# A change to a kernel

A Trainium2 kernel in raw Bass. Each change is traced through the code before it is run; then its result is given, and at the end why.

## The inputs

From the reference program:

~~~python
D_MODEL = 1024
BATCH = 1
SEQ = 1024
DEPTH = 1
CHUNK = 64
Q_BLOCK = 2 * CHUNK
N_META = 16
HEAD_DIM = 64
MIX_WIDTH = D_MODEL
ATTN_WIDTH = MIX_WIDTH // 2
CONV_WIDTH = MIX_WIDTH - ATTN_WIDTH
N_ATTN_HEADS = ATTN_WIDTH // HEAD_DIM
N_MIX_GROUPS = MIX_WIDTH // HEAD_DIM
CONV_K = 3
SPLIT_SIZES = (ATTN_WIDTH, ATTN_WIDTH, ATTN_WIDTH, N_ATTN_HEADS, CONV_WIDTH, CONV_WIDTH, CONV_WIDTH)
IN_WIDTH = sum(SPLIT_SIZES)
N_GROUPS = 4
EXPERTS_PER_GROUP = 8
N_EXPERTS = N_GROUPS * EXPERTS_PER_GROUP
TOP_K = 2
D_EXPERT = D_MODEL // 2
MOE_BLOCK = 128
EPS = 1e-6
kernel_name = "hymba_fox_shortconv_hmoe_block"
_drawn_inputs = setup_inputs
def setup_inputs(seed: int = 0) -> dict:
    key = jax.random.key(seed)
    ks = jax.random.split(key, 20)
    f32 = jnp.float32
    nrm = lambda k, shape, scale: jax.random.normal(k, shape, f32) * scale
    return {
        'x': nrm(ks[0], (BATCH, SEQ, D_MODEL), 1.0),
        'meta_tokens': nrm(ks[1], (N_META, D_MODEL), 1.0),
        'attn_norm': 1.0 + nrm(ks[2], (DEPTH, D_MODEL), 0.02),
        'w_in': nrm(ks[3], (DEPTH, D_MODEL, IN_WIDTH), D_MODEL ** -0.5),
        'b_forget': jax.random.uniform(ks[4], (DEPTH, N_ATTN_HEADS), f32, 1.0, 4.0),
        'conv_w': nrm(ks[5], (DEPTH, CONV_K, CONV_WIDTH), CONV_K ** -0.5),
        'mix_norm': 1.0 + nrm(ks[6], (DEPTH, MIX_WIDTH), 0.02),
        'w_out': nrm(ks[7], (DEPTH, MIX_WIDTH, D_MODEL), MIX_WIDTH ** -0.5),
        'ffn_norm': 1.0 + nrm(ks[8], (DEPTH, D_MODEL), 0.02),
        'w_router_group': nrm(ks[9], (DEPTH, D_MODEL, N_GROUPS), D_MODEL ** -0.5),
        'b_router_group': nrm(ks[10], (DEPTH, N_GROUPS), 0.01),
        'w_router_expert': nrm(ks[11], (DEPTH, D_MODEL, N_EXPERTS), D_MODEL ** -0.5),
        'b_router_expert': nrm(ks[12], (DEPTH, N_EXPERTS), 0.01),
        'w_gate': nrm(ks[13], (DEPTH, N_EXPERTS, D_MODEL, D_EXPERT), D_MODEL ** -0.5),
        'w_up': nrm(ks[14], (DEPTH, N_EXPERTS, D_MODEL, D_EXPERT), D_MODEL ** -0.5),
        'w_down': nrm(ks[15], (DEPTH, N_EXPERTS, D_EXPERT, D_MODEL), D_EXPERT ** -0.5),
        'final_norm': 1.0 + nrm(ks[16], (D_MODEL,), 0.02),
    }
def setup_inputs(seed=0):
    import zlib
    import numpy as np
    out = dict(_drawn_inputs(seed))
    spreads = {}
    factors = {'ffn_norm': 3.03, 'b_router_group': 6.559, 'b_router_expert': 6.368, 'final_norm': 2.858}
    for name, (base, spread) in spreads.items():
        noise = np.random.default_rng([zlib.crc32(name.encode()), seed]).standard_normal(out[name].shape)
        drawn = base * np.exp(spread * noise) if base else spread * noise
        out[name] = __import__('jax').numpy.asarray(drawn.astype(out[name].dtype))
    for name, factor in factors.items():
        out[name] = (out[name] * factor).astype(out[name].dtype)
    return out
~~~

## The kernel

This version passes the check below. Parts that the changes do not touch are left out, as marked.

~~~python
import concourse.bass as bass
from concourse import mybir
from contextlib import ExitStack
F32 = mybir.dt.float32
F32R = mybir.dt.float32r
BF16 = mybir.dt.bfloat16
I32 = mybir.dt.int32
ACT = mybir.ActivationFunctionType
ALU = mybir.AluOpType
AX = mybir.AxisListType
P = 128
SEQ, META, D = 1024, 16, 1024
L = SEQ + META
NT = SEQ // P
KD = D // P
HEADS, HD = 8, 64
PAIRS = HEADS // 2
AW, CW = 512, 512
Q0, K0, V0, F0, X0, B0, C0 = 0, 512, 1024, 1536, 1544, 2056, 2568
NG, EPG, NE, DE = 4, 8, 32, 512
# ... lines 21 to 23 left out
BLK = 96
OVB = 2 * SEQ // BLK // 2 * 2 + 2
NBLK = NE + OVB
UNITS, UNIT = 6, 2048
NB_LESS = SEQ // BLK
BANK = 512
CH = 348
LP = 3 * CH
# ... lines 32 to 34 left out
        self.eng, self.sem, self.base, self.n, self.off = eng, sem, 0, 0, None
    def link(self, ins):
        ins.then_inc(self.sem, 1)
        self.n += 1
        self.eng.wait_ge(self.sem, self.base + self.n if self.off is None else self.off + (self.base + self.n))
# ... lines 40 to 47 left out
class Core:
    def __init__(self, nc, ctx):
        self.nc, self.ctx, self.scope, self.spent = nc, ctx, ctx, []
    def sem(self, name):
        sem = self.scope.enter_context(self.nc.semaphore(name))
        if self.scope is not self.ctx:
            self.spent.append(sem)
        return sem
    def sb(self, ctx, name, shape, dt):
        return ctx.enter_context(self.nc.sbuf_tensor(name, shape, dt))
    def ps(self, ctx, name, shape, dt=F32):
        return ctx.enter_context(self.nc.psum_tensor(name, shape, dt))
# ... lines 60 to 86 left out
def three_passes(nc, out, xh, xl, wh, wl, first, last):
    nc.tensor.matmul(out, xh, wh, start=first, stop=False)
    nc.tensor.matmul(out, xh, wl, start=False, stop=False)
    return nc.tensor.matmul(out, xl, wh, start=False, stop=last)
PASSES = 3 * KD
def project(nc, c, outs, wh, wl, cols, m=P, a=0, b=PASSES):
# ... lines 93 to 98 left out
def tile_groups(i):
    full = list(range(i + 1))
    groups = [full[a:a + 4] for a in range(0, i + 1, 4)]
    if i % 2:
        if len(groups[-1]) <= 2:
            groups[-1].append("meta")
# ... lines 105 to 111 stand in the diff
    NGR = before[-1]
    NPV = STEPS // 2
    TAPS = 3
    FT = CW // P
    assert FT == PAIRS
    WT = 6
    NEXT = WT
    cuts = [(0, 8, 12, 16, 20, PASSES)] + [(0, 5, 10, 15, 20, PASSES)] * 2
    filler = {5 * t + a: (3 + t, cuts[t][a], cuts[t][a + 1]) for t in range(3) for a in range(5)}
# ... lines 121 to 128 stand in the diff
        ident_r = c.sb(ctx, "a_ident_r", [P, P], F32R)
        mask_r = c.sb(ctx, "a_mask_r", [P, P], F32R)
# ... lines 131 to 144 left out
        cv = c.sb(ctx, "v_cv", [P, LP], F32)
        f_w, f_wh, f_wl = (c.sb(ctx, "f_" + n, [P, KD, HEADS], dt) for n, dt in (("w", F32), ("wh", F32R), ("wl", F32R)))
        f_bias = c.sb(ctx, "f_bias", [HEADS, 1], F32)
        f_y, f_mag, f_soft, f_log, f_cum, f_one = (b[0:HEADS, 0:L] for b in (u, cv, tp[0], o, tp[1], cb))
# ... lines 149 to 163 stand in the diff
        xt = [c.mx[:, s, :] for s in range(3)]
        zt = [c.mx[:, 3 + s, :] for s in range(3)]
        gain = c.mx[:, 6, :]
        ss, ms, rs = (c.sb(ctx, "n_" + n, [P, PIECES], F32) for n in ("ss", "ms", "rs"))
        ring = [pt[:], po[:], pj[:, 2 * BANK:3 * BANK]]
        N = {n: c.sem("n_" + n) for n in ("gain_in", "squared", "logged", "rooted", "scaled", "turned", "hi", "lo", "mixg_in")}
        x_in = [c.sem(f"n_x_in{s}") for s in range(3)]
# ... lines 171 to 173 left out
        def load_first_weights(sp, t):
            col = (Q0, K0)[t]
            sp.dma_start(raw[t][:], w_in[0, :, col:col + P].rearrange("(k p) n -> p k n", p=P)).then_inc(raw_in[t], 16)
# ... lines 177 to 200 left out
            return META + P * (i + 1)
# ... lines 202 to 207 stand in the diff
                def load(i, t):
                    sp.wait_ge(S["split_lo"], i * WT + (t + 1))
                    col = (Q0, K0, V0, X0, C0, B0, Q0 + P, K0 + P)[t]
                    sp.dma_start(raw[t % 2][:], w_in[0, :, bass.ds(i * P + col, P)].rearrange("(k p) n -> p k n", p=P)
                                 ).then_inc(raw_in[t % 2], 16)
# ... lines 213 to 217 left out
                sp.dma_start(f_bias[:], b_forget[0, :].rearrange("(p o) -> p o", o=1)).then_inc(F["w_in"], 16)
                for t in range(TAPS):
                    for f in range(FT):
                        sp.dma_start(taps[:, t * FT + f:t * FT + f + 1],
                                     conv_w[0, t, f * P:(f + 1) * P].rearrange("(p o) -> p o", o=1)).then_inc(S["taps_in"], 16)
# ... lines 223 to 228 left out
                def pair(i, final):
                    def bias(h):
                        sp.wait_ge(S["topped"], i * STEPS + (STEPS + NT * h))
# ... lines 232 to 235 left out
                    for t in range(3, WT):
                        load(i, t)
                    bias(1)
# ... lines 239 to 244 stand in the diff
            @block.gpsimd
            def _(pool):
                pool.wait_ge(S["blanks_made"], 7)
                rows = [c.xrows[r:r + HD, :] for r in range(0, (NE + 2) * BLK, HD)] + [c.yrows[r:r + HD, :] for r in range(NE * BLK, NBLK * BLK, HD)]
                for n, to in enumerate(rows):
                    if n % 5 == 0:
                        pool.wait_ge(S["projected"], 4 + n // 5)
                    pool.dma_start(to, kl[lower, 1, 0:D].bitcast(F32)).then_inc(c.rows_blanked, 16)
                pool.wait_ge(c.rows_blanked, 16 * len(rows))
            @block.scalar
            def _(act):
                nc.scalar.preload_act_table_set(LN_AND_EXP)
                nc.scalar.activation(ident_r[:], c.ident[:], ACT.Copy).then_inc(S["masks_made"], 1)
                nc.scalar.activation(mask_r[:], c.maskneg[:], ACT.Copy).then_inc(S["masks_made"], 1)
                def split_high(i, t):
                    act.wait_ge(raw_in[t % 2], i * (16 * WT // 2) + 16 * (t // 2 + 1))
# ... lines 261 to 297 left out
                def pair(i, final):
                    def split(t):
                        split_high(i, t)
                    def projected(t):
# ... lines 302 to 318 left out
                    act.wait_ge(S["mixed"], i + 1)
                    nc.scalar.activation(in_chunks(o[:]), by_chunk(pj[:]), ACT.Copy).then_inc(S["v_copied"], 1)
                    act.wait_ge(S["v_turned"], i + 1)
                    vt = s3[:, 0:SEQ].rearrange("p (t f) -> p t f", f=P)
                    for h in range(2):
                        f = own_half[h]
                        nc.scalar.activation(v2[:, 0:NT, h, f], vt[:, :, f], ACT.Copy)
                        last = nc.scalar.activation(v2[0:META, NT, h, f], s3[0:META, 2 * BANK + f.start:2 * BANK + f.stop],
# ... lines 327 to 332 stand in the diff
                            nc.scalar.activation(in_chunks(cv[:]), by_chunk(pj[:]), ACT.Copy).then_inc(S["x_copied"], 1)
                            split(5)
                        if s >= 3 and s % 2 == 1:
# ... lines 336 to 338 left out
                            nc.scalar.activation(half[g % 2][own_half[h], :],
                                                 po[other_half[h], 0:2 * P],
                                                 ACT.Copy).then_inc(S["half_copied"], 1)
                        if s == 0:
                            softmax(0)
                        if 1 <= s <= STEPS:
# ... lines 345 to 347 left out
                            for a, group in enumerate(GR[r]):
                                n = before[r] + a
                                act.wait_ge(S["turned"], i * NGR + (n + 1))
                                cols = slice((r % 2) * P, (r % 2) * P + P)
# ... lines 352 to 356 left out
                                if "meta" in group:
                                    at = len(tiles) * P
                                    ins = nc.scalar.activation(pth[0:META, NT, :], pt[0:META, at:at + 2 * P], ACT.Copy)
# ... lines 360 to 377 stand in the diff
                    for n, (a, b) in sides(final):
                        act.wait_ge(S["averaged"], i + (n + 1))
# ... lines 380 to 385 stand in the diff
            @block.vector
            def _(dve):
                chain = Chain(dve, S["own"])
                link = chain.link
                dve.sem_inc(S["split_lo"], 2)
                dve.sem_inc(S["topped"], STEPS)
                dve.sem_inc(S["o_added"], 1)
                def split_low(i, t):
                    dve.wait_ge(S["split_hi"], i * WT + (t + 1))
                    nc.vector.tensor_tensor(wl[t % 2][:], raw[t % 2][:], wh[t % 2][:].bitcast(F32),
                                            ALU.subtract).then_inc(S["split_lo"], 1)
                for blank in (kl[lower, 1, :], kl[upper, 0, :], v2[:, NT, :, :], pth[:, NT, :], ptl[:, NT, :]):
                    nc.vector.memset(blank.bitcast(F32), 0.0).then_inc(S["blanks_made"], 1)
                link(nc.vector.memset(f_one, 1.0))
                nc.vector.memset(c.zh[:, :, L:LP].bitcast(F32), 0.0).then_inc(S["blanks_made"], 1)
                nc.vector.memset(c.zl[:, :, L:LP].bitcast(F32), 0.0).then_inc(S["blanks_made"], 1)
# ... lines 402 to 416 left out
                nc.vector.tensor_tensor(f_wl[:], f_w[:], f_wh[:].bitcast(F32), ALU.subtract).then_inc(F["w_lo"], 1)
# ... lines 418 to 438 left out
                dve.sem_inc(S["mixed"], 1)
                dve.wait_ge(S["taps_in"], 16 * TAPS * FT)
                dve.wait_ge(N["mixg_in"], 16 * KD)
                def pair(i, final):
# ... lines 443 to 452 left out
                    for h in range(2):
                        f = own_half[h]
                        last = nc.vector.tensor_tensor(in_chunks(kl[f, h, :]), by_chunk(s3[f, :]),
# ... lines 456 to 460 left out
                    for h in range(2):
                        f, g = own_half[h], other_half[h]
                        nc.vector.tensor_tensor(v2[:, 0:NT, h, g], vt[:, :, f], v2[:, 0:NT, h, f].bitcast(F32),
                                                ALU.subtract)
                        last = nc.vector.tensor_tensor(v2[0:META, NT, h, g],
                                                       s3[0:META, 2 * BANK + f.start:2 * BANK + f.stop],
# ... lines 467 to 472 stand in the diff
                            if s % 2 == 0:
                                nc.vector.tensor_copy(meta_probs[:], tp[0][:, 0:META]).then_inc(S["meta_kept"], 1)
                        if s < STEPS:
                            h, w = s // NT, width(s % NT)
                            dve.wait_ge(S["scored"], i * STEPS + (s + 1))
# ... lines 478 to 481 left out
                            dve.sem_inc(S["passed"], 1)
# ... lines 483 to 493 left out
                        if 1 <= s <= STEPS:
                            r = s - 1
                            for a, group in enumerate(GR[r]):
                                n = before[r] + a
                                dve.wait_ge(S["pt_hi"], i * NGR + (n + 1))
                                cols = slice((r % 2) * P, (r % 2) * P + P)
                                tiles = [kt for kt in group if kt != "meta"]
                                if tiles:
                                    kt = slice(tiles[0], tiles[-1] + 1)
                                    ins = nc.vector.tensor_tensor(
                                        ptl[:, kt, cols], pt[:, 0:len(tiles) * P].rearrange("p (t q) -> p t q", q=P),
                                        pth[:, kt, cols].bitcast(F32), ALU.subtract)
                                if "meta" in group:
                                    at = len(tiles) * P
# ... lines 508 to 513 stand in the diff
                            dve.wait_ge(S["x_copied"], i + 1)
                            dve.wait_ge(S["projected"], i * WT + 7)
                            nc.vector.tensor_tensor(in_chunks(u[:]), in_chunks(cv[:]), by_chunk(pj[:]),
                                                    ALU.mult).then_inc(S["u_done"], 1)
                        if s in (10, 11, 12):
                            t = s - 10
                            src = u[:, META - (TAPS - 1) + t:META - (TAPS - 1) + t + SEQ]
                            w = taps[:, bass.ds(i + t * FT, 1)]
                            if t == 0:
                                dve.wait_ge(S["u_done"], i + 1)
# ... lines 524 to 529 left out
                        if s == STEPS - 2:
                            dve.wait_ge(S["projected"], i * WT + 8)
                            nc.vector.tensor_tensor(cv[:, 0:SEQ], cv[:, 0:SEQ], pj[:, 0:SEQ], ALU.mult).then_inc(S["gated"], 1)
                        if s == STEPS:
                            dve.wait_ge(S["probs"], i * STEPS + STEPS)
                            link(nc.vector.reciprocal(rden[:], den[:]))
                            dve.wait_ge(S["meta_kept"], i * NPV + NPV)
# ... lines 537 to 542 stand in the diff
                        return nc.vector.scalar_tensor_tensor(
                            out=c.mx[:, bass.ds(i + col, 1), a:b].rearrange("p o t -> p (o t)"), in0=value[:, a:b],
                            scalar=c.mixg[:, bass.ds(i + col, 1)], in1=root[:, a:b], op0=ALU.mult, op1=ALU.mult)
                    dve.wait_ge(S["spread"], i + 1)
                    dve.wait_ge(S["o_added"], i * NPV + (NPV + 1))
                    ins = nc.vector.tensor_tensor(o[:, 0:BANK], o[:, 0:BANK], s3[:, 2 * BANK:3 * BANK], ALU.mult)
                    if final:
# ... lines 550 to 559 stand in the diff
                chain.leave(PAIRS - 1)
                pair(PAIRS - 1, True)
            @block.tensor
            def _(pe):
                pe.sem_inc(S["projected"], 2)
                def scores(s):
                    h, q = s // NT, s % NT
                    ps, w = s3, width(q)
# ... lines 568 to 617 left out
                def pair(i, final):
# ... lines 619 to 630 left out
                    def fill(part):
                        if part:
                            t, a, b = part
# ... lines 634 to 639 stand in the diff
                    tile(i, 2)
                    for name in ("v_copied", "k_lo"):
# ... lines 642 to 644 left out
                    nc.tensor.transpose(s3[0:META, 2 * BANK:2 * BANK + P], o[:, 0:META], c.ident[:]).then_inc(S["v_turned"], 1)
                    for s in range(STEPS + 2):
# ... lines 647 to 650 left out
                        if s < STEPS:
                            if s >= 1:
                                pe.wait_ge(S["topped"], i * STEPS + (STEPS + s))
# ... lines 654 to 671 left out
                        if 1 <= s <= STEPS:
                            r = s - 1
                            pe.wait_ge(S["probs"], i * STEPS + (r + 1))
                            for a, group in enumerate(GR[r]):
# ... lines 676 to 679 left out
                                for kt in group:
# ... lines 681 to 687 left out
                                                                 tp[r % 2][:, META + kt * P:META + (kt + 1) * P],
                                                                 c.ident[:])
# ... lines 690 to 695 stand in the diff
                            for t in range(NT):
                                out = s3[:, 2 * BANK + t * P:2 * BANK + (t + 1) * P] if t < NT // 2 else \
# ... lines 698 to 703 stand in the diff
                            fill(parts[1])
                            fill(parts[2])
                        if s == STEPS:
                            pe.wait_ge(S["topped"], i * STEPS + (STEPS + STEPS))
                            pe.wait_ge(S["c_squared"], i + 1)
                            average(u, "c_averaged")
                    pe.wait_ge(S["c_ln"], i + 1)
# ... lines 711 to 729 stand in the diff
        gain = c.sb(ctx, "o_gain", [P, D], F32)
# ... lines 731 to 734 left out
        ss, ms, rs = (c.sb(ctx, "o_" + n, [P, NT], F32) for n in ("ss", "ms", "rs"))
# ... lines 736 to 742 left out
        masked = [f(f"masked{j}", [P, NE]) for j in range(2)]
        ed = f("ed", [P, NE])
        gexp = f("gexp", [P, NT, NG])
# ... lines 746 to 766 stand in the diff
            return buf[:].rearrange("q (k b l) -> q b l k", k=KD, b=KD)
# ... lines 768 to 783 stand in the diff
                for k in range(KD):
# ... lines 785 to 801 stand in the diff
            def _(pool):
                nc.gpsimd.iota(down4_i[:], pattern=[[-1, NG]], base=NG, channel_multiplier=0)
                nc.gpsimd.iota(down32_i[:], pattern=[[-BLK, NE]], base=NE * BLK, channel_multiplier=0)
                nc.gpsimd.iota(ints_i[:], pattern=[[1, NE]], base=0, channel_multiplier=0)
                nc.gpsimd.iota(limits_i[:], pattern=[[BLK, NB_LESS]], base=BLK, channel_multiplier=0)
                nc.gpsimd.iota(spare_i[:], pattern=[[2 * P, NT], [P, 2]], base=NE * BLK, channel_multiplier=1).then_inc(S["made"], 1)
                for sem in c.spent:
                    pool.sem_clear(sem)
# ... lines 810 to 817 left out
            def _(act):
                def mix_high(t):
                    if t >= 2:
                        act.wait_ge(S["multiplied"], 2 * t - 2)
                    nc.scalar.activation(mh[t % 2][:], mix_tile(t), ACT.Copy).then_inc(S["m_hi"], 1)
                def weigh(t):
                    act.wait_ge(S["marked"], t + 1)
# ... lines 825 to 836 stand in the diff
                    if t >= 2:
                        act.wait_ge(S["logits"], t - 1)
                    nc.scalar.activation(three(z2t[t % 2]), mix_tile(t), ACT.Square, accum_out=ss[:, at]).then_inc(S["squared"], 1)
                    act.wait_ge(S["squared"], t + 1)
                    nc.scalar.activation(ms[:, at], ss[:, at], ACT.Ln, scale=1.0 / D, bias=c.eps[:, 0:1]).then_inc(S["logged"], 1)
                    act.wait_ge(S["logged"], t + 1)
                    nc.scalar.activation(rs[:, at], ms[:, at], ACT.Exp, scale=-0.5).then_inc(S["rooted"], 1)
# ... lines 844 to 846 left out
                    nc.scalar.activation(z2t[t % 2][:], pz[:], ACT.Copy).then_inc(S["t_copied"], 1)
# ... lines 848 to 851 left out
            def _(dve):
                link = Chain(dve, S["own"]).link
                V = nc.vector
                def mix_low(t):
                    dve.wait_ge(S["m_hi"], t + 1)
                    V.tensor_tensor(ml[t % 2][:], mix_tile(t), mh[t % 2][:].bitcast(F32), ALU.subtract).then_inc(S["m_lo"], 1)
# ... lines 858 to 863 left out
                def mark(t):
# ... lines 865 to 885 left out
                    V.tensor_tensor(ediff[:, at], emax[1][:, at], emax[0][:, at], ALU.subtract).then_inc(S["marked"], 1)
                def place(t):
# ... lines 888 to 893 left out
                    link(V.scalar_tensor_tensor(out=slot[:], in0=r, scalar=TOP, in1=at_x[:, t, :], op0=ALU.add, op1=ALU.subtract))
                    link(V.tensor_scalar(late[:], r, BLK - 0.5, 2 * TOP, ALU.is_gt, ALU.mult))
# ... lines 896 to 907 stand in the diff
                    link(V.tensor_copy(as_float[:], ints[:]))
                link(V.memset(c.seen[:, 0, :], 0.0))
                residual(0, 0)
                for t in range(NT):
# ... lines 912 to 916 left out
                    dve.wait_ge(S["rooted"], t + 1)
# ... lines 918 to 937 left out
            def _(pe):
# ... lines 939 to 947 left out
                def products(t, b, ks):
                    for k in ks:
# ... lines 950 to 960 stand in the diff
                        pe.wait_ge(S["m_lo"], t + 2)
                        if t >= 1:
                            pe.wait_ge(S["h2_done"], 2 * t - 1)
# ... lines 964 to 970 left out
                    for k in range(KD):
                        pe.wait_ge(S["h2_done"], 2 * t + k // 4 + 1)
# ... lines 973 to 990 left out
def unit(raw, j, e, w_gate, w_up, w_down):
    n, w = (DE, (w_gate, w_up)[j // 2]) if j < 4 else (D, w_down)
    half = UNIT // n
    rows = w[0, bass.ds(e, 1), :, :].rearrange("o (p k) n -> p (o k) n", p=P)
    return raw[:].rearrange("p (k n) -> p k n", n=n), rows[:, (j % 2) * half:(j % 2 + 1) * half, :]
# ... lines 996 to 1008 stand in the diff
        hh = c.sb(ctx, tag + "_hh", [P, DE // P * BLK], F32R)
        hl = c.sb(ctx, tag + "_hl", [P, DE // P * BLK], F32R)
        ys = [c.sb(ctx, f"{tag}_ys{s}", [BLK, D], F32) for s in range(2)]
        pg = c.ps(ctx, tag + "_pg", [BLK, BANK])
        pu = c.ps(ctx, tag + "_pu", [BLK, BANK])
        px = c.ps(ctx, tag + "_px", [P, D])
# ... lines 1015 to 1025 stand in the diff
        block_i, block_f = f("block_i", [P, NB], I32), f("block_f", [P, NB])
        lane_i, lane = f("lane_i", [P, 1], I32), f("lane", [P, 1])
        pick = f("pick", [P, NT, NE])
# ... lines 1029 to 1039 left out
    S = {n: c.sem(f"{tag}_{n}") for n in ("w_hi", "w_lo", "unit_used", "x_turned", "x_hi", "x_lo",
                                          "silu_done", "h_done", "h_turned", "h_hi", "h_lo",
                                          "y_copied", "ids_ready", "counted", "made", "placed", "collected", "listed", "ended", "own", "passed")}
    raw_in = [c.sem(f"{tag}_raw_in{j}") for j in range(UNITS)] if dynamic else c.raw_in
# ... lines 1044 to 1052 left out
    GATE, UP, DOWN = (0, 1), (2, 3), (4, 5)
# ... lines 1054 to 1087 left out
    def used(N, kind, shift=INNER):
# ... lines 1089 to 1091 left out
    def block_sp(sp):
# ... lines 1093 to 1096 left out
        def step(i, u, N, shift):
# ... lines 1098 to 1107 left out
            for kind in kinds(shift):
# ... lines 1109 to 1113 left out
                to, src = unit(raw[j], kind, behind if kind in DOWN else e, w_gate, w_up, w_down)
# ... lines 1115 to 1189 left out
        act.sem_inc(S["w_hi"], 2)
        rounds(act, step)
    def block_dve(dve):
        dve.sem_inc(S["w_lo"], UNITS + 2)
# ... lines 1194 to 1199 left out
        link = Chain(dve, S["own"]).link
        V = nc.vector
# ... lines 1202 to 1261 left out
            nc.vector.tensor_tensor(wl[s][:], raw[j][:], wh[s][:].bitcast(F32), ALU.subtract).then_inc(S["w_lo"], 1)
# ... lines 1263 to 1360 left out
    S = {n: c.sem("e_" + n) for n in ("gain_in", "added", "summed", "squared", "logged", "rooted", "done")}
# ... lines 1362 to 1410 left out
def program(nc, x, meta_tokens, attn_norm, w_in, b_forget, conv_w, mix_norm, w_out, ffn_norm, w_router_group,
            b_router_group, w_router_expert, b_router_expert, w_gate, w_up, w_down, final_norm, out):
    with ExitStack() as ctx:
# ... lines 1414 to 1422 left out
        c.mx = c.sb(ctx, "mx", [P, KD, SEQ], F32)
# ... lines 1424 to 1434 left out
        c.rows_blanked = c.sem("rows_blanked")
        c.scattered = [c.sem(f"scattered{s}") for s in range(2)]
        c.xrows = nc.dram_tensor("xrows", [NE * BLK + 2 * NT * P, D], F32, kind="Internal").ap()
        c.z2rows = nc.dram_tensor("z2rows", [SEQ, D], F32, kind="Internal").ap()
        c.yrows = nc.dram_tensor("yrows", [NBLK * BLK, D], F32, kind="Internal").ap()
        with ExitStack() as early:
            c.scope = early
# ... lines 1442 to 1453 stand in the diff
        main = experts(c, nc, stage, "m", NE // 2, 0, w_gate, w_up, w_down)
        more = experts(c, nc, stage, "x", None, NE, w_gate, w_up, w_down)
# ... lines 1456 to 1499 left out
~~~

## The check

Each version is built for the chip and then run in the instruction-level simulator with its race detector on. The run must end, and the outputs must be finite and agree with the reference within bounds. A version can fail by a data race, a semaphore race, a deadlock, NaN or inf, wrong values, a read of memory that it has not written, or a refusal by the build. The simulator fills memory that was never written with NaN and refuses most reads of bytes that still belong to an earlier tile.

## Change 1, to the kernel above

~~~diff
--- before.py
+++ after.py
@@ -105,7 +105,7 @@
         else:
             groups.append(["meta"])
     return groups
-def mixers(c, nc, x, meta_tokens, attn_norm, w_in, b_forget, conv_w, mix_norm):
+def mixers(c, nc, x, meta_tokens, attn_norm, w_in, b_forget, conv_w, mix_norm, w_out):
     GR = [tile_groups(i) for i in range(NT)] * 2
     STEPS = 2 * NT
     before = [sum(len(g) for g in GR[:s]) for s in range(STEPS + 1)]
@@ -121,8 +121,7 @@
     filler.update({STEPS - 1: (NEXT, 0, 7), STEPS: (NEXT, 7, 16), STEPS + 1: (NEXT, 16, PASSES)})
     with ExitStack() as ctx:
         raw = [c.sb(ctx, f"a_raw{s}", [P, KD, P], F32) for s in range(2)]
-        wh = [c.sb(ctx, f"a_wh{t}", [P, KD, P], F32R) for t in range(2)]
-        wl = [c.sb(ctx, f"a_wl{t}", [P, KD, P], F32R) for t in range(2)]
+        wh, wl = c.wh, c.wl
         qs = c.sb(ctx, "a_qs", [P, 2, SEQ], F32R)
         kh = c.sb(ctx, "a_kh", [P, 2, LP], F32R)
         kl = c.sb(ctx, "a_kl", [P, 2, LP], F32R)
@@ -149,15 +148,16 @@
         F = {n: c.sem("f_" + n) for n in ("w_in", "w_hi", "w_lo", "multiplied", "y_done", "mag_done", "exp_done",
                                           "soft_done", "log_done", "cum_done", "stored")}
         s3 = c.ps(ctx, "a_s3", [P, 3 * BANK])
-        pj = c.ps(ctx, "a_pj", [P, 3 * BANK])
+        pj = c.pj
         pt = c.ps(ctx, "a_pt", [P, BANK])
         po = c.ps(ctx, "a_po", [P, BANK])
         names = ("split_hi", "split_lo", "projected", "q_hi", "q_lo", "k_hi", "k_lo", "v_copied", "v_turned", "v_hi",
                  "v_lo", "scored", "topped", "probs", "turned", "pt_hi", "pt_lo", "pv_done", "half_copied", "o_added",
                  "rden_done", "spread", "meta_kept", "o_scaled", "squared", "averaged", "rooted", "mixed", "cb_in", "taps_in",
-                 "x_copied", "u_done", "gated", "c_squared", "c_averaged", "c_rooted", "c_ln", "o_ln", "masks_made", "blanks_made", "own", "passed")
+                 "x_copied", "u_done", "gated", "c_squared", "c_averaged", "c_rooted", "c_ln", "o_ln", "masks_made", "blanks_made", "out_hi", "out_lo", "tile_hi", "tile_lo", "conv_mixed", "own", "passed")
         S = {n: c.sem("a_" + n) for n in names}
         raw_in = [c.sem(f"a_raw_in{s}") for s in range(2)]
+        out_in = [c.sem(f"a_out_in{s}") for s in range(2)]
         PIECES = 1 + NT
         rows = [META] + [P] * NT
         starts = [0] + [META + t * P for t in range(NT)]
@@ -202,6 +202,14 @@
         def sides(final):
             cuts = (0, BANK, SEQ) if final else (0, SEQ)
             return list(enumerate(zip(cuts, cuts[1:])))
+        OUT = (0, 1, 2, 4, 5, 6, 7, 3)
+        FIRST_TILE = slice(0, P)
+        def out_raw(n):
+            return raw[n % 2][:].rearrange("p k n -> p (k n)")
+        def old_blocks(ap):
+            return ap.rearrange("p (a b) t -> p a b t", b=PAIRS)[:, :, 0:PAIRS - 1, FIRST_TILE]
+        def own_blocks(ap):
+            return ap.rearrange("p (a b) t -> p a b t", b=PAIRS)[:, :, PAIRS - 1, FIRST_TILE]
         with nc.Block() as block:
             @block.sync
             def _(sp):
@@ -239,6 +247,13 @@
                     for t in range(WT, WT + 2):
                         if not final:
                             load(i, t)
+                    if final:
+                        for n, k in enumerate(OUT):
+                            if n < 2:
+                                sp.wait_ge(S["split_lo"], i * WT + (n + 7))
+                            else:
+                                sp.wait_ge(S["out_lo"], n - 1)
+                            sp.dma_start(out_raw(n), w_out[0, k * P:(k + 1) * P, :]).then_inc(out_in[n % 2], 16)
                 with sp.Fori(0, PAIRS - 1) as i:
                     pair(i, False)
                 pair(PAIRS - 1, True)
@@ -327,6 +342,11 @@
                                                     ACT.Copy)
                     last.then_inc(S["v_hi"], 1)
                     split(4)
+                    def out_high(n):
+                        if final:
+                            act.wait_ge(S["projected"], i * WT + 8)
+                            act.wait_ge(out_in[n % 2], 16 * (n // 2 + 1))
+                            nc.scalar.activation(c.zh[:, OUT[n], 0:D], out_raw(n), ACT.Copy).then_inc(S["out_hi"], 1)
                     for s in range(STEPS + 2):
                         if s == 5:
                             projected(3)
@@ -360,18 +380,26 @@
                                 ins.then_inc(S["pt_hi"], 1)
                                 if a == 0 and s < STEPS:
                                     softmax(s)
+                                if s >= STEPS - 1:
+                                    out_high(2 * (s - STEPS + 1) + a)
                         if s == 10 and not final:
                             split(NEXT)
                         if s == STEPS - 1:
+                            if final:
+                                act.wait_ge(S["projected"], i * WT + 7)
+                                nc.scalar.activation(old_blocks(wh[0]), old_blocks(c.mx), ACT.Copy).then_inc(S["tile_hi"], 1)
                             act.wait_ge(S["gated"], i + 1)
                             nc.scalar.activation(u[:, 0:SEQ], cv[:, 0:SEQ], ACT.Square).then_inc(S["c_squared"], 1)
                             if not final:
                                 split(NEXT + 1)
                         if s == STEPS:
+                            out_high(5)
                             act.wait_ge(S["c_averaged"], i + 1)
                             nc.scalar.activation(u[:, 0:SEQ], s3[:, 0:SEQ], ACT.Ln, bias=c.eps[:, 0:1]).then_inc(S["c_ln"], 1)
                             act.wait_ge(S["c_ln"], i + 1)
                             nc.scalar.activation(u[:, 0:SEQ], u[:, 0:SEQ], ACT.Exp, scale=-0.5).then_inc(S["c_rooted"], 1)
+                            out_high(6)
+                            out_high(7)
                     for n, (a, b) in sides(final):
                         act.wait_ge(S["o_scaled"], i + (n + 1))
                         nc.scalar.activation(tp[0][:, a:b], o[:, a:b], ACT.Square).then_inc(S["squared"], 1)
@@ -380,6 +408,10 @@
                         nc.scalar.activation(tp[1][:, a:b], s3[:, a:b], ACT.Ln, bias=c.eps[:, 0:1]).then_inc(S["o_ln"], 1)
                         act.wait_ge(S["o_ln"], i + (n + 1))
                         nc.scalar.activation(tp[1][:, a:b], tp[1][:, a:b], ACT.Exp, scale=-0.5).then_inc(S["rooted"], 1)
+                    if final:
+                        act.wait_ge(S["conv_mixed"], 1)
+                        act.wait_ge(S["mixed"], i + 2)
+                        nc.scalar.activation(own_blocks(wh[0]), own_blocks(c.mx), ACT.Copy).then_inc(S["tile_hi"], 1)
                 with act.Fori(0, PAIRS - 1) as i:
                     pair(i, False)
                 pair(PAIRS - 1, True)
@@ -467,6 +499,11 @@
                                                        v2[0:META, NT, h, f].bitcast(F32), ALU.subtract)
                     last.then_inc(S["v_lo"], 1)
                     split(4)
+                    def out_low(n):
+                        if final:
+                            dve.wait_ge(S["out_hi"], n + 1)
+                            nc.vector.tensor_tensor(c.zl[:, OUT[n], 0:D], out_raw(n), c.zh[:, OUT[n], 0:D].bitcast(F32),
+                                                    ALU.subtract).then_inc(S["out_lo"], 1)
                     for s in range(STEPS + 2):
                         if s >= 2 and s <= STEPS:
                             dve.wait_ge(S["turned"], i * NGR + before[s - 1])
@@ -508,6 +545,12 @@
                                     ins = nc.vector.tensor_tensor(ptl[0:META, NT, :], pt[0:META, at:at + 2 * P],
                                                                   pth[0:META, NT, :].bitcast(F32), ALU.subtract)
                                 ins.then_inc(S["pt_lo"], 1)
+                                if s >= STEPS - 1:
+                                    out_low(2 * (s - STEPS + 1) + a)
+                                if final and s == STEPS and a == 0:
+                                    dve.wait_ge(S["tile_hi"], 1)
+                                    nc.vector.tensor_tensor(old_blocks(wl[0]), old_blocks(c.mx), old_blocks(wh[0]).bitcast(F32),
+                                                            ALU.subtract).then_inc(S["tile_lo"], 1)
                         if s == 6:
                             split(5)
                         if s == 9:
@@ -537,6 +580,8 @@
                             nc.vector.tensor_copy(tp[0][:, 0:SEQ].rearrange("p (t h f) -> p t h f", t=NT, h=2),
                                                   rden[:].rearrange("p (h t o) -> p t h o", h=2, o=1).to_broadcast(
                                                       [P, NT, 2, HD])).then_inc(S["rden_done"], 1)
+                            for n in (5, 6, 7):
+                                out_low(n)
                             if not final:
                                 split(NEXT + 1)
                     def mix(value, root, col, a=0, b=SEQ):
@@ -550,10 +595,18 @@
                         ins.then_inc(S["o_scaled"], 1)
                     nc.vector.tensor_tensor(o[:, BANK:SEQ], o[:, BANK:SEQ], pt[:], ALU.mult).then_inc(S["o_scaled"], 1)
                     dve.wait_ge(S["c_rooted"], i + 1)
-                    link(mix(cv, u, PAIRS))
+                    if final:
+                        mix(cv, u, PAIRS).then_inc(S["conv_mixed"], 1)
+                        dve.wait_ge(S["conv_mixed"], 1)
+                    else:
+                        link(mix(cv, u, PAIRS))
                     for n, (a, b) in sides(final):
                         dve.wait_ge(S["rooted"], i + (n + 1))
                         mix(o, tp[1], 0, a, b).then_inc(S["mixed"], 1)
+                    if final:
+                        dve.wait_ge(S["tile_hi"], 2)
+                        nc.vector.tensor_tensor(own_blocks(wl[0]), own_blocks(c.mx), own_blocks(wh[0]).bitcast(F32),
+                                                ALU.subtract).then_inc(S["tile_lo"], 1)
                 with dve.Fori(0, PAIRS - 1) as i:
                     chain.enter(i, STEPS + 5)
                     pair(i, False)
@@ -634,6 +687,17 @@
                             if a == 0:
                                 pe.wait_ge(S[("v_copied", "x_copied", "u_done", "gated")[t - 3]], i + 1)
                             tile(i, t, a, b)
+                    def out_product(n):
+                        if final:
+                            k = OUT[n]
+                            if n == 0:
+                                pe.wait_ge(S["gated"], i + 1)
+                            pe.wait_ge(S["tile_lo"], 1 if n < 6 else 2)
+                            pe.wait_ge(S["out_lo"], n + 1)
+                            for b in range(2):
+                                cols = slice(b * BANK, (b + 1) * BANK)
+                                three_passes(nc, pj[:, cols], wh[0][:, k, :], wl[0][:, k, :], c.zh[:, k, cols], c.zl[:, k, cols],
+                                             n == 0, n == KD - 1)
                     pe.wait_ge(S["o_ln"], i)
                     tile(i, 1)
                     pe.wait_ge(S["q_lo"], i + 1)
@@ -690,6 +754,8 @@
                                     at += P
                                 mm.then_inc(S["turned"], 1)
                                 fill(parts[1 + a] if a < 2 else None)
+                                if s == STEPS and a >= 1:
+                                    out_product(a - 1)
                         elif s > STEPS:
                             pe.wait_ge(S["rden_done"], i + 1)
                             pe.wait_ge(S["pt_lo"], i * NGR + NGR)
@@ -698,6 +764,7 @@
                                     pt[:, (t - NT // 2) * P:(t - NT // 2 + 1) * P]
                                 mm = nc.tensor.transpose(out, tp[0][:, t * P:(t + 1) * P], c.ident[:])
                             mm.then_inc(S["spread"], 1)
+                            out_product(2)
                             fill(parts[1])
                             fill(parts[2])
                         else:
@@ -711,19 +778,16 @@
                     for n, (a, b) in sides(final):
                         pe.wait_ge(S["squared"], i + (n + 1))
                         average(tp[0], "averaged", a, b)
+                    for n in range(3, KD):
+                        out_product(n)
                 with pe.Fori(0, PAIRS - 1) as i:
                     pair(i, False)
                 pair(PAIRS - 1, True)
 def output_projection(c, nc, x, w_out, ffn_norm, w_rg, b_rg, w_re, b_re, w_gate, w_up, w_down):
     NR = NG + NE
-    SLOTS = 4
     TOP = float(NE * BLK)
     with ExitStack() as ctx:
-        raw = [c.raw[s // 2][:, s % 2 * D:(s % 2 + 1) * D] for s in range(SLOTS)]
-        wh = c.sb(ctx, "o_wh", [P, KD, D], F32R)
-        wl = c.sb(ctx, "o_wl", [P, KD, D], F32R)
-        mh = [c.sb(ctx, f"o_mh{s}", [P, KD, P], F32R) for s in range(2)]
-        ml = [c.sb(ctx, f"o_ml{s}", [P, KD, P], F32R) for s in range(2)]
+        wh, wl, mh, ml = c.zh, c.zl, c.wh, c.wl
         xt = [c.sb(ctx, f"o_x{s}", [P, D], F32) for s in range(2)]
         z2 = [c.sb(ctx, f"o_z2{s}", [P, D], F32) for s in range(2)]
         z2t = [c.sb(ctx, f"o_z2t{s}", [P, D], F32) for s in range(2)]
@@ -746,21 +810,20 @@
         at_x = f("at_x", [P, NT, 2])
         slot, late, scratch = f("slot", [P, 2]), f("late", [P, 2]), f("scratch", [P, 2, NE])
         both = f("both", [P, NT, NE], BF16)
-        ph = [c.ps(ctx, f"o_ph{s}", [P, D]) for s in range(2)]
+        ph = [c.pj[:, 0:D], c.ps(ctx, "o_ph", [P, D])]
         pz = c.ps(ctx, "o_pz", [P, D])
-        pl = c.ps(ctx, "o_pl", [P, BANK])
+        pl = c.pj[:, 2 * BANK:3 * BANK]
         pr = c.ps(ctx, "o_pr", [P, BANK])
-        S = {n: c.sem("o_" + n) for n in ("w_hi", "w_lo", "m_hi", "m_lo", "multiplied", "h2_done", "squared", "logged", "rooted",
+        S = {n: c.sem("o_" + n) for n in ("m_hi", "m_lo", "multiplied", "h2_done", "squared", "logged", "rooted",
                                           "z2_done", "turned", "t_copied", "logits", "logits_out", "made", "marked",
                                           "ranked", "placed", "weighed", "gained", "own")}
-        raw_in = [c.sem(f"o_raw_in{s}") for s in range(SLOTS)]
         x_in = [c.sem(f"o_x_in{s}") for s in range(2)]
         stored = [c.sem(f"o_stored{s}") for s in range(2)]
         small_in = c.sem("o_small_in")
         def mix_tile(t):
             return c.mx[:, :, t * P:(t + 1) * P]
         def three(buf):
-            return buf[:].rearrange("p (k t) -> p k t", k=KD)
+            return (buf if buf is ph[0] else buf[:]).rearrange("p (k t) -> p k t", k=KD)
         def by_tile(ap):
             return ap.rearrange("q b (l k) -> q b l k", k=KD)
         def by_lane(buf):
@@ -768,16 +831,8 @@
         with nc.Block() as block:
             @block.sync
             def _(sp):
-                def weights(k):
-                    if k >= SLOTS:
-                        sp.wait_ge(S["w_lo"], k - SLOTS + 1)
-                    sp.dma_start(raw[k % SLOTS], w_out[0, k * P:(k + 1) * P, :]).then_inc(raw_in[k % SLOTS], 16)
-                for k in range(SLOTS):
-                    weights(k)
                 for t in range(2):
                     sp.dma_start(xt[t][:], x[0, t * P:(t + 1) * P, :]).then_inc(x_in[t], 16)
-                for k in range(SLOTS, KD):
-                    weights(k)
                 sp.dma_start(gain[:], ffn_norm[0, :].partition_broadcast(P)).then_inc(small_in, 16)
                 sp.dma_start(wr[:, :, 0:NG], w_rg[0].rearrange("(k p) n -> p k n", p=P)).then_inc(small_in, 16)
                 sp.dma_start(wr[:, :, NG:NR], w_re[0].rearrange("(k p) n -> p k n", p=P)).then_inc(small_in, 16)
@@ -785,17 +840,15 @@
                     sp.dma_start(gr[:, k:k + 1], ffn_norm[0, k * P:(k + 1) * P].rearrange("(p o) -> p o", o=1)).then_inc(small_in, 16)
                 sp.dma_start(br[:, 0:NG], b_rg[0, :].partition_broadcast(P)).then_inc(small_in, 16)
                 sp.dma_start(br[:, NG:NR], b_re[0, :].partition_broadcast(P)).then_inc(small_in, 16)
+                for e, kind, j in [(0, 0, 2), (0, 1, 3), (0, 2, 4), (0, 3, 5), (1, 0, 0), (1, 1, 1)]:
+                    to, src = unit(c.raw[j], kind, e, w_gate, w_up, w_down)
+                    sp.dma_start(to, src).then_inc(c.raw_in[j], 16)
                 for t in range(NT):
                     if t + 2 < NT:
                         sp.wait_ge(S["h2_done"], 2 * t + 2)
                         sp.dma_start(xt[t % 2][:], x[0, (t + 2) * P:(t + 3) * P, :]).then_inc(x_in[t % 2], 16)
                     sp.wait_ge(S["z2_done"], t + 1)
                     sp.dma_start(c.z2rows[t * P:(t + 1) * P, :], z2[t % 2][:]).then_inc(stored[t % 2], 16)
-                    if t == 0:
-                        sp.wait_ge(S["w_lo"], KD)
-                        for e, kind, j in [(0, 0, 2), (0, 1, 3), (0, 2, 4), (0, 3, 5), (1, 0, 0), (1, 1, 1)]:
-                            to, src = unit(c.raw[j], kind, e, w_gate, w_up, w_down)
-                            sp.dma_start(to, src).then_inc(c.raw_in[j], 16)
                 for s in range(2):
                     sp.wait_ge(stored[s], 16 * (NT // 2))
             @block.gpsimd
@@ -825,12 +878,8 @@
                     nc.scalar.activation(gexp[:, t, :], c.logits[:, t, 0:NG], ACT.Exp, bias=ngmax[:, t:t + 1],
                                          accum_out=c.gsum[:, t:t + 1]).then_inc(S["weighed"], 1)
                     nc.scalar.activation(c.eexp[:, t:t + 1], ediff[:, t:t + 1], ACT.Exp).then_inc(S["weighed"], 1)
-                mix_high(0)
-                for k in range(KD):
-                    act.wait_ge(raw_in[k % SLOTS], 16 * (k // SLOTS + 1))
-                    nc.scalar.activation(wh[:, k, :], raw[k % SLOTS], ACT.Copy).then_inc(S["w_hi"], 1)
-                    if k == 3:
-                        mix_high(1)
+                act.sem_inc(S["m_hi"], 1)
+                mix_high(1)
                 for t in range(NT):
                     at = slice(t, t + 1)
                     act.wait_ge(S["h2_done"], 2 * t + 2)
@@ -896,12 +945,8 @@
                     link(V.tensor_tensor(slot[:], slot[:], late[:], ALU.add))
                     V.tensor_tensor(c.slot_of[:].rearrange("p (j t) -> p j t", j=2)[:, :, t], slot[:], spare[:, t, :],
                                     ALU.min).then_inc(S["placed"], 1)
-                mix_low(0)
-                for k in range(KD):
-                    dve.wait_ge(S["w_hi"], k + 1)
-                    V.tensor_tensor(wl[:, k, :], raw[k % SLOTS], wh[:, k, :].bitcast(F32), ALU.subtract).then_inc(S["w_lo"], 1)
-                    if k == 3:
-                        mix_low(1)
+                dve.sem_inc(S["m_lo"], 1)
+                mix_low(1)
                 dve.wait_ge(S["made"], 1)
                 for as_float, ints in ((down4, down4_i), (down32, down32_i), (spare, spare_i), (c.ints, ints_i),
                                        (c.limits, limits_i)):
@@ -950,11 +995,7 @@
                         mm = product(t, k, b)
                     if k == KD - 1:
                         mm.then_inc(S["multiplied"], 1)
-                pe.wait_ge(S["m_lo"], 1)
-                for k in range(KD):
-                    pe.wait_ge(S["w_lo"], k + 1)
-                    for b in range(2):
-                        products(0, b, [k])
+                pe.sem_inc(S["multiplied"], 2)
                 for t in range(NT):
                     ahead = t + 1 < NT
                     if ahead:
@@ -996,13 +1037,15 @@
 def experts(c, nc, ctx, tag, pairs, block0, w_gate, w_up, w_down):
     dynamic = pairs is None
     RING = 4
-    raw = c.raw
     if not dynamic:
         wh = [c.sb(ctx, f"{tag}_wh{s}", [P, UNIT], F32R) for s in range(RING)]
         wl = [c.sb(ctx, f"{tag}_wl{s}", [P, UNIT], F32R) for s in range(RING)]
-        xg = [c.sb(ctx, f"{tag}_xg{s}", [BLK, D], F32) for s in range(2)]
         xh = [c.sb(ctx, f"{tag}_xh{s}", [P, KD * BLK], F32R) for s in range(2)]
         xl = [c.sb(ctx, f"{tag}_xl{s}", [P, KD * BLK], F32R) for s in range(2)]
+        over = c.sb(ctx, tag + "_over", [P, NE, NB_LESS], F32)
+        for j in range(UNITS):
+            c.sb(ctx, f"room_of_raw{j}", [P, UNIT], F32)
+        xg = [c.sb(ctx, f"{tag}_xg{s}", [BLK, D], F32) for s in range(2)]
         ids = [c.sb(ctx, f"{tag}_ids{s}", [BLK, 1], I32) for s in range(2)]
         act_g = c.sb(ctx, tag + "_act_g", [BLK, DE], F32)
         hid = c.sb(ctx, tag + "_hid", [BLK, DE], F32)
@@ -1015,11 +1058,12 @@
         phid = c.ps(ctx, tag + "_phid", [P, BANK])
         py = c.ps(ctx, tag + "_py", [BLK, D])
         p_tot = c.ps(ctx, tag + "_p_tot", [P, BANK])
-        c.shared = wh, wl, xg, xh, xl, ids, act_g, hid, hh, hl, ys, pg, pu, px, phid, py, p_tot
+        c.shared = wh, wl, xg, xh, xl, ids, act_g, hid, hh, hl, ys, pg, pu, px, phid, py, p_tot, over
     else:
-        wh, wl, xg, xh, xl, ids, act_g, hid, hh, hl, ys, pg, pu, px, phid, py, p_tot = c.shared
+        wh, wl, xg, xh, xl, ids, act_g, hid, hh, hl, ys, pg, pu, px, phid, py, p_tot, over = c.shared
+    raw = c.raw
     f = lambda name, shape, dt=F32: c.sb(ctx, tag + "_" + name, shape, dt)
-    over, onee, pairs_f, fits = f("over", [P, NE, NB_LESS]), f("onee", [P, NE]), f("pairs_f", [P, 1]), f("fits", [P, OVB // 2 + 1])
+    onee, pairs_f, fits = f("onee", [P, NE]), f("pairs_f", [P, 1]), f("fits", [P, OVB // 2 + 1])
     if dynamic:
         NB = OVB + 1
         row_i, row_f = f("row_i", [P, BLK], I32), f("row_f", [P, BLK])
@@ -1442,12 +1486,15 @@
             with ExitStack() as zctx:
                 c.zh = c.sb(zctx, "zh", [P, KD, LP], F32R)
                 c.zl = c.sb(zctx, "zl", [P, KD, LP], F32R)
-                mixers(c, nc, x, meta_tokens, attn_norm, w_in, b_forget, conv_w, mix_norm)
-            c.scope = ctx
-            c.raw = [c.sb(ctx, f"raw{j}", [P, UNIT], F32) for j in range(UNITS)]
-            c.raw_in = [c.sem(f"first_raw_in{j}") for j in range(UNITS)]
-            output_projection(c, nc, x, w_out, ffn_norm, w_router_group, b_router_group, w_router_expert, b_router_expert,
-                              w_gate, w_up, w_down)
+                c.wh = [c.sb(zctx, f"wh{t}", [P, KD, P], F32R) for t in range(2)]
+                c.wl = [c.sb(zctx, f"wl{t}", [P, KD, P], F32R) for t in range(2)]
+                c.pj = c.ps(zctx, "pj", [P, 3 * BANK])
+                mixers(c, nc, x, meta_tokens, attn_norm, w_in, b_forget, conv_w, mix_norm, w_out)
+                c.scope = ctx
+                c.raw = [c.sb(zctx, f"first_raw{j}", [P, UNIT], F32) for j in range(UNITS)]
+                c.raw_in = [c.sem(f"first_raw_in{j}") for j in range(UNITS)]
+                output_projection(c, nc, x, w_out, ffn_norm, w_router_group, b_router_group, w_router_expert, b_router_expert,
+                                  w_gate, w_up, w_down)
         c.more = {}
         c.final_gain = c.sb(ctx, "final_gain", [P, D], F32)
         stage = ExitStack()
~~~

### Trace

**Step 1. Hunks in order.**
- `mixers` gains `w_out`.
- `wh, wl` become `c.wh, c.wl`. `pj` becomes `c.pj` (3 banks).
- Five semaphores join `S`: `out_hi`, `out_lo`, `tile_hi`, `tile_lo`, `conv_mixed`. `out_in[2]` is new.
- Helpers `OUT`, `out_raw`, `old_blocks`, `own_blocks` appear.
- SP in the final pair loads eight blocks of 128 rows of `w_out` into `raw`.
- ACT gets `out_high` (raw to `c.zh`) and two copies of mix tile 0 into `wh[0]`.
- DVE gets `out_low` (to `c.zl`) and two subtractions into `wl[0]`. One `link` becomes `conv_mixed`.
- PE gets `out_product` into `pj[:, 0:1024]`.
- `output_projection` drops its weight load and tile 0 products, and aliases `wh, wl, mh, ml, ph[0], pl`.
- Expert preloads move earlier.
- `experts` reorders buffers, adds `room_of_raw`, and shares `over`.
- `c.raw` moves into `zctx`.

**Step 2. Are the raw buffers free before `w_out` lands?** `split_lo` starts at 2, so after tile t it is `i*WT+t+3`. DMA n=0 waits for `i*WT+7`, which is tile 4 and frees `raw[0]`. n=1 waits for +8, which is tile 5 and frees `raw[1]`. n=2 waits for `out_lo` 1 and n=7 for 6, which is `out_low(5)`, the last reader of `raw[1]`. `out_in[n%2]` is awaited at 16, 32, 48, 64 with only one DMA in flight on each, so the full-increment rule for DMA semaphores in the Trainium skill's DMA page is kept.

**Step 3. Does every n occur once?** `tile_groups(6)` gives two groups, so s=15 makes n=0,1. `tile_groups(7)` has eight tiles plus `["meta"]`, so s=16 makes 2,3,4. ACT then issues 5, 6, 7. DVE issues 5, 6, 7 after `rden_done`. `out_hi` and `out_lo` both run 1 to 8 in order.

**Step 4. Is `c.zh` still read when overwritten?** Tile t completion is `projected` = `i*WT+t+3`, consistent with `gated` waiting for +8 for tile 5. `out_high` waits for +8, so the last projection has ended. `zl` is written only after `out_hi`, which carries that order. Non-final pairs do nothing under `if final`. Whether the omitted PE lines drop the NEXT fillers in the final pair is unseen, but no raw data is loaded for them there.

**Step 5. `wh[0]` and `wl[0]`.** Tile 4 is the last user of `wh[0]`, and ACT waits for +7 before `old_blocks`. Those blocks of `c.mx` are k=0,1,2,4,5,6. ACT waited earlier for `mixed` ≥ i+1 = 4, that is the initial 1 plus pairs 0, 1, 2. The conv mix of those pairs came before, under `link`. DVE waits for `tile_hi` 1 before `wl[0]`.

The own blocks are k=3 and 7. ACT waits for `conv_mixed` 1 and `mixed` ≥ 5. The final pair increments `mixed` twice; the first is columns 0:512, which covers tokens 0:128. The second writes 512:1024, which is disjoint. `OUT` ends 7, 3, and those wait for `tile_lo` 2. PE reads other k blocks meanwhile, which are separate bytes.

**Step 6. Operands.** `old_blocks(c.mx)` has free steps 4096, 1024, 1 with counts 2, 3, 128: three free dimensions and partitions in dim 0. That fits the three-pattern form of `tensor_tensor`. Matmul operands are F32R and the outputs are single banks of 512.

**Step 7. `pj` accumulation.** Its last reader is `gated`, awaited at n=0. Each bank begins with `start` on the first pass of n=0 and ends at n=7. Averages go to `s3`, transposes to `pt` and `s3`, and the matmuls that end in `pv_done` to `po`, so no other group clears those banks.

**Step 8. Deadlock at s=15 and 16?** DVE at s=15, a=0 increments `pt_lo`, then waits for `out_hi` 1. ACT reaches it after `softmax(15)`, whose topping DVE already made. PE's group 1 needs only that `pt_lo`.

At s=16, PE after group 1 waits for `tile_lo` 1. DVE gives it after `out_low(2)`, which needs `out_hi` 3, group 0 and DMA 2 (`out_lo` 1). None needs a later PE step.

ACT's `out_high(5)` stands before `c_averaged`. Its DMA needs `out_lo` 4, from group 1. `out_high(6)` follows `c_averaged`; PE's average needs `c_squared`, issued at s=15, and no DVE work behind `out_low(6)`. `out_high(7)` needs `out_lo` 6, from `out_low(5)`, whose `out_hi` 6 precedes. PE at s=17 waits for `rden_done`, issued before DVE's 5, 6, 7. The chain runs out.

**Step 9. Tail on DVE.** The replaced `link` is in the final pair only, so the loop still makes its 21 links for `chain.enter(i, STEPS+5)`. The own-block subtraction follows `tile_hi` 2, which follows `mixed` 5, so its read of fresh `c.mx` is ordered by a semaphore, as the VectorE page of the Trainium skill requires.

**Step 10. Second block counters.** `m_hi` and `m_lo` each start with a 1 for tile 0, and `mix_low(1)` waits for 2. PE adds 2 to `multiplied`, matching two halves. `mix_high(2)` waits for 2. `residual(0, 0)` reads `pj` finished in the previous block. The removed `w_hi`/`w_lo` waits guarded buffers now filled there. The preload no longer needs `w_lo` KD because `c.raw` no longer holds `w_out`.

**Step 11. PSUM space.** Mixers: 3+3+1+1 = 8 banks. Output: 3+2+2+1 = 8. `pl` is bank 2 of `pj`, apart from `ph[0]`.

**Step 12. Does `c.raw` survive into the experts?** Before it in `zctx`: `zh` and `zl` at 8*1044*4 = 33408 each, and 8192 + 8192 for the `wh` and `wl` pairs: 83200 bytes. Afterwards: `final_gain` 4096, ring 65536, `xh`/`xl` 12288, `over` 32*10*4 = 1280: 83200 bytes. `room_of_raw` therefore sits exactly on `first_raw`, and nothing else of the stage overlaps it. Reads go through the old handle to bytes that the DMA wrote and no other tensor of the stage writes.

**Step 13. SBUF space in the output stage.** Before, 49152+65536+16384 = 131072; now 83200+49152 = 132352, a growth of 1280 bytes. Printed large items add `mx` 32768, row buffers 24576 and `gain` 4096: 193792 of about 212992. The small tensors are partly unseen, so the total cannot be formed.

**Step 14. Shared `over`.** Both `experts` calls now use one buffer. Its writers and readers are left out; sharing is harmful if conflicting accesses to it by the two calls are not ordered.

**Step 15. Weighing.** No fault follows from the printed lines. The riskiest new access is the expert read of `c.raw` after `zctx` closes; `c.sb(ctx, f"room_of_raw{j}", ...)` at the equal 83200-byte offset closes it. Residual doubt lies in SBUF total, shared `over` and handle use. The forecast is a pass.

Verdict before the run: it passes the check (chance of passing: 77 in 100).

### Result

The version passed the check. It also gave the right result on a Trainium2 chip.

## Why change 1 passed

A near version read memory that it had not written, or went out of bounds:

~~~text
RuntimeError: Attempt to read data for sbuf tensor raw2 (id: 127) accessed memory that's potentially conflicting with
  - first_raw2 (line 57, 
~~~

From that version to this one:

~~~diff
--- before.py
+++ after.py
@@ -1044,5 +1044,6 @@
         xl = [c.sb(ctx, f"{tag}_xl{s}", [P, KD * BLK], F32R) for s in range(2)]
         over = c.sb(ctx, tag + "_over", [P, NE, NB_LESS], F32)
-        c.raw = [c.sb(ctx, f"raw{j}", [P, UNIT], F32) for j in range(UNITS)]
+        for j in range(UNITS):
+            c.sb(ctx, f"room_of_raw{j}", [P, UNIT], F32)
         xg = [c.sb(ctx, f"{tag}_xg{s}", [BLK, D], F32) for s in range(2)]
         ids = [c.sb(ctx, f"{tag}_ids{s}", [BLK, 1], I32) for s in range(2)]
~~~

The weak place is the handover of the expert preloads. SP fills six units with `unit(c.raw[j], ...)` while those tensors are `first_raw{j}` inside `zctx`. `experts` reads them after `zctx` closes, so their bytes must stay untouched and be read under the name that wrote them.

Two things secure this. `raw = c.raw` keeps the old handles. `c.sb(ctx, f"room_of_raw{j}", ...)` reserves the room: before `first_raw0` stand 66816 bytes of `zh`/`zl` and 16384 of `wh`/`wl`, 83200 in all. Before `room_of_raw0` stand `final_gain` 4096, the ring 65536, `xh`/`xl` 12288 and `over` 1280, again 83200. No other stage tensor lands on the loaded bytes.

The near version rebound `c.raw` to new tensors `raw{j}` at that place. Its loads had gone in as `first_raw2`, and the read went through `raw2`. The message names exactly this pair: a read of `raw2` conflicts with `first_raw2`. By the message and the check's description, the simulator's rule is that bytes that still belong to an earlier tensor may in most cases not be read under a later one. The equal address is computed from the code. Whether the near version would give right values on a chip was not run.

The trace in hindsight. The forecast was right. Step 12 decided it: both offsets recount to 83200, and it names the old handle as the reader, which is what the near version changed. The result settles the doubts of steps 13 and 14: the SBUF total fits, and the shared `over` does no harm in the checked runs. Step 7 rested on left-out lines for where the averages write, and step 4 left the final pair's fillers unseen. Step 14 never reached the readers of `over`.

To carry over. When tensors filled early are handed to a later scope, check that later allocations keep off their bytes until the last read and that readers keep the handle the DMA wrote through; most reads under a new name at an equal address, of bytes that still belong to the earlier tensor, are refused by this simulator.
